# A change to a kernel

A Trainium2 kernel in raw Bass. Each change is traced through the code before it is run; then its result is given, and at the end why.

## The inputs

From the reference program:

~~~python
D_MODEL = 1024
BATCH = 1
SEQ = 256
DEPTH = 2
CTX_LEN = 256
GRID_W = 64
HEAD_DIM = 64
N_GROUPS = 4
GROUP_W = D_MODEL // N_GROUPS
MIX_W = N_GROUPS * GROUP_W
HEADS_PER_GROUP = GROUP_W // HEAD_DIM
CHUNK = 128
DIFF_D = HEAD_DIM // 2
NA_ROWS = 8
NA_COLS = 16
NA_QCOLS = 16
NA_KCOLS = 32
N_EXPERTS = 16
EXPERT_FF = D_MODEL
CAPACITY_FACTOR = 2
ROPE_BASE = 10000.0
EPS = 1e-6
DIFF_Q_BLOCK = 128
A_END = 2 * GROUP_W
B_END = A_END + GROUP_W
C_END = B_END + 3 * GROUP_W
IN_W = C_END + 3 * GROUP_W
N_MIXERS = 2
N_LRU_LAYERS = (DEPTH + 1) // 2
N_POOL_LAYERS = DEPTH // 2
D_FF = 11 * D_MODEL // 4
D_RNN = 5 * D_MODEL // 4
LRU_HEADS = 16
LRU_HEAD_DIM = D_RNN // LRU_HEADS
CONV_WIDTH = 4
LRU_C = 8.0
POOL_WINDOWS = (2, 4, 8, 16)
POOL_GROUPS = len(POOL_WINDOWS)
POOL_GROUP_DIM = D_MODEL // POOL_GROUPS
PLE_DIM = 256
RMS_EPS = 1e-6
_drawn_inputs = setup_inputs
def setup_inputs(seed=0):
    out = dict(first_inputs(seed))
    for name, value in second_inputs(seed + 1).items():
        if name != "x":
            out[name + "_2"] = value
    return out
def setup_inputs(seed=0):
    import zlib
    import numpy as np
    out = dict(_drawn_inputs(seed))
    spreads = {}
    factors = {'norm1_g': 5.895,
     'norm2_g': 5.801,
     'head_out_g': 4.436,
     'sgu_b': 199.858,
     'diff_qn_g': 8.0,
     'diff_kn_g': 8.0,
     'diff_lambda': 3.467,
     'na_qn_g': 8.0,
     'na_kn_g': 8.0,
     'na_rpb': 8.0,
     'lru_conv_b_2': 167.872,
     'lru_b_a_2': 200.0,
     'lru_b_x_2': 200.0,
     'pool_b_2': 56.217,
     'ple_norm_2': 194.432,
     'ffn1_norm_2': 8.0,
     'mix_norm_2': 5.462,
     'lru_w_a_2': 41.592,
     'lru_w_x_2': 23.392,
     'lru_a_param_2': 37.936,
     'pool_scale_2': 6.268,
     'ffn2_norm_2': 8.0,
     'lru_w_in_2': 8.0,
     'lru_conv_w_2': 8.0,
     'lru_w_out_2': 8.0,
     'ple_w_gate_2': 2.841}
    for name, (base, spread) in spreads.items():
        noise = np.random.default_rng([zlib.crc32(name.encode()), seed]).standard_normal(out[name].shape)
        drawn = base * np.exp(spread * noise) if base else spread * noise
        out[name] = jnp.asarray(drawn.astype(out[name].dtype))
    for name, factor in factors.items():
        out[name] = (out[name] * factor).astype(out[name].dtype)
    return out
~~~

## The kernel

This version passes the check below. Parts that the changes do not touch are left out, as marked.

~~~python
from contextlib import ExitStack
import math
import numpy as np
import concourse.bass as bass
from concourse import mybir
F32 = mybir.dt.float32
F32R = mybir.dt.float32r
BF16 = mybir.dt.bfloat16
ALU = mybir.AluOpType
ACT = mybir.ActivationFunctionType
AX = mybir.AxisListType.X
P = 128
D = 1024
KT = D // P
N = 256
# ... lines 16 to 20 left out
DIFF = HEAD // 2
GRID_W = 64
NA_ROWS, NA_COLS = 8, 16
EXPERTS = 16
CAP = 2 * N // EXPERTS
D_FF = 11 * D // 4
FT = D_FF // P
# ... lines 28 to 42 left out
CONST = {"ident": P, "slot_row": CAP, "slot_col": 1, "band_c": P // DIFF, "band_d": P // HEAD, "cos": 4 * DIFF, "sin": 4 * DIFF}
# ... lines 44 to 47 left out
    at = 0
# ... lines 49 to 61 left out
COUNTS = {
# ... lines 63 to 71 left out
    "h_turned": 8, "h_tok_lead": 8, "h_tok_rest": 8,
    "aff": 1, "aff_turned": 1, "slots": 1, "slots_turned": 1, "spread_rows": 2, "spread": 2, "aff_copied": 2,
    "gather_ready": 2, "scatter_ready": 2, "gathered": 16, "picked_act": 8, "picked_dve": 8,
    "exp_silu": 16, "exp_hid": 16, "exp_turned": 16, "exp_hid_t": 16, "o_act": 16, "o_dve": 16,
    "moe_out": 32, "moe_added": 32,
}
def before(name, layer):
    return COUNTS[name] * layer
# ... lines 80 to 89 left out
def build(nc, dram, out_t):
    ctx = ExitStack()
    with ctx:
# ... lines 93 to 95 left out
        def sem(name):
            if name not in sems:
                sems[name] = ctx.enter_context(nc.semaphore(name))
            return sems[name]
# ... lines 100 to 110 left out
        router_sb = sb("router_sb", [P, LAYERS, KT, EXPERTS])
# ... lines 112 to 123 left out
        ps = ctx.enter_context(nc.psum_tensor("ps", [P, 8, 512], F32))
        def part(lo, hi):
            return arena[:, lo:hi]
        ycat = part(0, 4096).rearrange("p (t f) -> p t f", t=4)
        gated = part(4096, 6144).rearrange("p (t f) -> p t f", t=4)
        uv = part(4096, 6144).rearrange("p (t c w f) -> p t c w f", t=4, c=2, w=2)
        qk_c = part(6144, 8192).rearrange("p (t f) -> p t f", t=4)
        expo = part(4096, 7168).rearrange("p (b f) -> p b f", b=6)
        q_band = part(7168, 8192).rearrange("p (b f) -> p b f", b=8)
        qk_d = part(8192, 10240).rearrange("p (t f) -> p t f", t=4)
        vals = part(10240, 12288).rearrange("p (t f) -> p t f", t=4)
        fourier_in = part(12288, 13312).rearrange("p (c f) -> p c f", c=2)
        w_t = part(12288, 13312).rearrange("p (b k f) -> p b k f", b=2, k=4)
        qk_t = part(13312, 15360).rearrange("p (b f) -> p b f", b=4)
        sgu_t = part(15360, 15872).rearrange("p (h f) -> p h f", h=HEADS)
        ada_rows = part(15872, 16384)
        sq_c = sq_d = sq_v = swapped = part(13312, 15360)
        rstd = part(4096, 4608)
        in_lead, out_lead = h_buf_r, h_buf_r
        in_exact = part(0, 4096).rearrange("p (k t) -> p k t", k=KT)
        in_rest, out_rest = (arena_r[:, a:a + 4096].rearrange("p (k t) -> p k t", k=KT) for a in (0, 4096))
        h_flat = h_buf[:, :, :].rearrange("p k t -> p (k t)")
        rel_bias = h_flat[:, 0:2048].rearrange("p (q h f) -> p q h f", q=2, h=HEADS)
        att = h_flat[:, 2048:2048 + ATT_W]
        y_sq = att[:, columns(ATT, "cos_n").start:columns(ATT, "sin_n").stop]
        logits_t = part(2560, 3072)
# ... lines 150 to 156 stand in the diff
        o_lat, o_ctx = part(6144, 7168), part(7168, 8192)
        scatter = part(8192, 10240).rearrange("p (s g t) -> p s g t", s=2, g=4)
        gather = arena_r[:, 14336:16384].rearrange("p (t e s) -> p t e s", t=4, e=EXPERTS)
        hid_exp, hid_exp_t = h_flat[:, 2048:2560], h_flat[:, 2560:3072]
        h_lead, h_rest = h_buf_r[:, :, 0:N], h_buf_r[:, :, N:2 * N]
        rstd2 = part(0, 256)
        silu_f = part(512, 1536).rearrange("p (f t) -> p f t", f=4)
        hid_f = part(1536, 2560).rearrange("p (f t) -> p f t", f=4)
        hid_lead, hid_rest = (arena_r[:, a:a + 1024].rearrange("p (f t) -> p f t", f=4) for a in (512, 1536))
        l_gate = part(2560, 5120).rearrange("p (o t) -> p o t", o=RT)
        l_pad = part(5120, 5120 + RT * 260).rearrange("p (o t) -> p o t", o=RT)
        l_a = part(5120, 7680).rearrange("p (o t) -> p o t", o=RT)
        l_x = part(7760, 10320).rearrange("p (o t) -> p o t", o=RT)
        l_r = part(10320, 12880).rearrange("p (o t) -> p o t", o=RT)
        l_i = part(12880, 15440).rearrange("p (o t) -> p o t", o=RT)
        y_lead, y_rest = (arena_r[:, a:a + RT * N].rearrange("p (o t) -> p o t", o=RT) for a in (12880, 2560))
        pool_a = part(2560, 4608).rearrange("p (k t) -> p k t", k=KT)
        pool_b = part(4608, 6656).rearrange("p (k t) -> p k t", k=KT)
        pool_u = part(6656, 8704).rearrange("p (k t) -> p k t", k=KT)
        pool_y = part(9728, 11776).rearrange("p (k t) -> p k t", k=KT)
        pool_inv = part(8704, 9728).rearrange("p (g t) -> p g t", g=4)
        ident = const[:, columns(CONST, "ident")]
        slot_row = const[:, columns(CONST, "slot_row")]
        slot_col = const[:, columns(CONST, "slot_col")]
        mix_ss = small[:, 0:112]
        c_max, c_den = small[:, 112:144], small[:, 144:176]
        d_max, d_den = small[:, 176:192], small[:, 192:208]
        y_ss = small[:, 208:272]
        logit = small[:, 320:384]
        Y_PIECES = [(GROUP * i, HEADS, 4 * HEADS * i) for i in range(4)]
        r_max, r_sum = small[:, 384:388], small[:, 388:392]
        lam_tmp = small[:, 392:456]
        lam_sum, neg_lam = small[:, 456:458], small[:, 458:459]
        pool_bias = small[:, 460:468]
# ... lines 191 to 204 stand in the diff
        norms += [(N, 1, False)] * (4 * LAYERS + 1)
        def in_halves(i):
            return i >= 2 * LAYERS and i not in (POOL_NORM, LAST_NORM)
        scaled_before = [sum(KT * s for j, (_, s, _) in enumerate(norms[:i]) if not in_halves(j))
                         for i in range(len(norms) + 1)]
        shifted_before = [sum(KT * s for _, s, sh in norms[:i] if sh) for i in range(len(norms) + 1)]
        NORM_END = scaled_before[-1]
        weights_used = sem("weights_used")
        slot_loaded = [sem(f"slot_loaded{i}") for i in range(SLOTS)]
        chunk_at = {}
        loads, halved = [], []
        def stream(key, *chunks):
            chunk_at[key] = len(loads)
            for dmas, floats in chunks:
                loads.append(dmas)
                halved.append(floats)
        PLAIN, HALVED = (1, 0), (1, SLOT)
        for l in range(LAYERS):
            if l == 0:
                stream(("ada", 0), *[PLAIN] * 4)
            stream(("w_in", l), HALVED, HALVED, HALVED, (2, SLOT), (1, KT * GROUP))
            if l == 0:
                for step in range(1, 5):
                    stream(("ada", step), *[PLAIN] * 4)
            stream(("w_out", l), HALVED, HALVED)
            if l == 0:
                stream(("ada", 5), *[PLAIN] * 4)
            stream(("experts", l), *[PLAIN] * 6 * EXPERTS)
        GROUPS = [min(4, FT - f) for f in range(0, FT, 4)]
        FFN_CHUNKS = [(1, D * g) for g in GROUPS[:-1] for _ in range(3)] + [(2, 2 * D * GROUPS[-1]), (1, D * GROUPS[-1])]
        FFN_BANKS = 2 * len(GROUPS)
# ... lines 236 to 248 left out
        last_user, at = {}, 0
# ... lines 250 to 264 left out
        def halve_lead(act, n, it=None):
# ... lines 266 to 269 left out
            act.activation(halves(n)[0][:, 0:halved[n]], slot(n)[:, 0:halved[n]], ACT.Copy).then_inc(sem("chunk_lead"), 1)
# ... lines 271 to 281 left out
        def _(sp):
# ... lines 283 to 312 left out
            for l in range(LAYERS):
# ... lines 314 to 331 left out
                for e in range(EXPERTS):
# ... lines 333 to 358 left out
        def _(pool):
            for l in range(LAYERS):
                if l > 0:
                    pool.wait_ge(sem("qk_ready"), 2 + before("qk_ready", l - 1))
                    pool.wait_ge(sem("sgu_done"), 1 + before("sgu_done", l - 1))
                    pool.wait_ge(sem("moe_added"), LAST_GROUP + KT + before("moe_added", l - 1))
# ... lines 365 to 421 left out
        def squares(i):
            return part(0, 4096).rearrange("p (k t) -> p k t", k=KT) if i < 4 else \
                part(2560, 4608).rearrange("p (k t) -> p k t", k=KT)
# ... lines 425 to 449 left out
        def norm_squares_lead(act, i, gain, added):
            name, start, tiles = added
            for k in range(0, KT, 2):
                act.wait_ge(sem(name), start + (k + 1) // tiles + 1)
                act.activation(squares(i)[:, k:k + 2, :], x_res[:, k:k + 2, 0:N], ACT.Square).then_inc(sem("norm_squares"), 2)
                for j in (k, k + 1):
                    act.activation(h_lead[:, j, :], x_res[:, j, 0:N], ACT.Copy, scale=gain(j)).then_inc(sem("norm_led"), 1)
# ... lines 457 to 509 left out
        def norm_tile(eng, i, k):
            _, streams, shifted = norms[i]
# ... lines 512 to 514 left out
            name, done = ("norm_shifted", shifted_before) if shifted else ("norm_scaled", scaled_before)
            eng.wait_ge(sem(name), done[i] + (k + 1) * streams)
        SC = GROUP // P
        @block.tensor
        def _(pe):
# ... lines 520 to 528 left out
            def half_cols(pair, lo, hi):
                return pair[0][:, lo:hi], pair[1][:, lo:hi]
# ... lines 531 to 560 left out
            def projection(l):
# ... lines 562 to 564 left out
                for j, (c, t, lo, width, engine) in enumerate(jobs):
# ... lines 566 to 573 left out
                    for k in range(KT):
# ... lines 575 to 582 left out
                        elif c == 3:
# ... lines 584 to 626 left out
            def turn_qk(l, which):
                src = (qk_c, qk_d)[which]
                if which == 0:
                    for engine in ("act", "dve"):
                        pe.wait_ge(sem(f"proj_read_{engine}"), sum(j[4] == engine for j in proj_jobs(l)) + before(f"proj_read_{engine}", l))
                pe.wait_ge(sem("qk_ready"), which + 1 + before("qk_ready", l))
# ... lines 633 to 741 left out
            def route(l):
                tiles = 4 if l == 0 else 2
                streams = tiles // 2
                rows_ = 48 if l == 0 else 16
                for k in range(KT):
                    norm_tile(pe, 2 * l + 1, k)
                    mm = pe.matmul(ps[0:EXPERTS, 5, 0:P * tiles], router_sb[:, l, k, :], h_buf[:, k, 0:P * tiles],
                                   start=k == 0, stop=k == KT - 1)
                mm.then_inc(sem("logits"), 1)
                for j in range(2 * tiles):
                    half, t = divmod(j, tiles)
                    if j >= 4:
                        pe.wait_ge(sem("h_tok_rest"), j - 3 + before("h_tok_rest", l))
                    for k in range(4):
                        mm = pe.transpose(ps[:, 1 + j % 4, P * k:P * k + P], h_buf[:, 4 * half + k, P * t:P * t + P], ident)
                    mm.then_inc(sem("h_turned"), 1)
                    if j == 1:
                        pe.wait_ge(sem("logits_copied"), 1 + before("logits_copied", l))
                        for t in range(tiles):
                            mm = pe.transpose(ps[:, 0, EXPERTS * t:EXPERTS * t + EXPERTS],
                                              logits_t[0:EXPERTS, P * t:P * t + P], ident[0:EXPERTS, 0:EXPERTS])
                        mm.then_inc(sem("logits_turned"), 1)
                if l == 0:
                    ada_turn(5)
                pe.wait_ge(sem("aff"), 1 + before("aff", l))
                for t in range(tiles):
                    mm = pe.transpose(ps[0:EXPERTS, 0, P * t:P * t + P], logit[:, EXPERTS * t:EXPERTS * t + EXPERTS], ident)
                mm.then_inc(sem("aff_turned"), 1)
                pe.wait_ge(sem("slots"), 1 + before("slots", l))
                for a in range(2):
                    mm = pe.transpose(ps[:, 0, 48 * a:48 * a + rows_], slot_id[0:rows_, P * a:P * a + P],
                                      ident[0:rows_, 0:rows_])
                mm.then_inc(sem("slots_turned"), 1)
# ... lines 775 to 800 stand in the diff
                if s:
                    pe.wait_ge(sem("scatter_ready"), s + before("scatter_ready", l))
                for g in range(4):
                    mm = pe.matmul(ps[:, 4 + g, :], expand[:, P * g:P * g + P],
                                   spread_rows[0:64, s, :, :].rearrange("p w t -> p (w t)"), start=True, stop=True)
                mm.then_inc(sem("spread"), 1)
            def scatter_group(l, g):
                streams = 2 if l == 0 else 1
                pe.wait_ge(sem("o_act"), 4 * g + 4 + before("o_act", l))
                pe.wait_ge(sem("o_dve"), 4 * g + 4 + before("o_dve", l))
                for d in range(KT):
                    if KT * g + d >= 4:
                        pe.wait_ge(sem("moe_added"), KT * g + d - 3 + before("moe_added", l))
                    for s in range(streams):
                        mm = pe.matmul(ps[:, 4 + d % 4, N * s:N * s + N], (o_lat, o_ctx)[s][:, P * d:P * d + P],
                                       scatter[:, s, g, :], start=True, stop=True)
                    mm.then_inc(sem("moe_out"), 1)
            def experts(l):
                m = 2 * CAP if l == 0 else CAP
                streams = m // CAP
                hid_t = hid_exp_t[:, 0:8 * m].rearrange("p (j h m) -> p j h m", j=4, h=2)
# ... lines 822 to 831 stand in the diff
                            if k % 4 == 0:
                                chunk(c)
                            if k == 0 and which == 0 and e:
                                pe.wait_ge(sem("exp_silu"), e + before("exp_silu", l))
                            if k == 0 and which == 1 and e:
                                pe.wait_ge(sem("exp_hid"), e + before("exp_hid", l))
                            for half in range(2):
                                at = D * (k % 4) + 512 * half
                                mm = pe.matmul(ps[half * m:half * m + m, which, :], xe[:, k, :], slot(c)[:, at:at + 512],
# ... lines 841 to 852 stand in the diff
                    mm.then_inc(sem("exp_turned"), 1)
                    pe.wait_ge(sem("exp_hid_t"), e + 1 + before("exp_hid_t", l))
                    if e:
                        pe.wait_ge(sem("o_act"), e + before("o_act", l))
                        pe.wait_ge(sem("o_dve"), e + before("o_dve", l))
                    for k in range(KT):
                        c = n + 4 + k // 4
                        if k % 4 == 0:
                            chunk(c)
                        for half in range(2):
                            at = D * (k % 4) + 512 * half
                            mm = pe.matmul(ps[half * m:half * m + m, 3, :], hid_t[:, k % 4, k // 4, :], slot(c)[:, at:at + 512],
                                           start=k == 0, stop=k == KT - 1)
                        if k % 4 == 3:
                            mm.then_inc(weights_used, 1)
                scatter_group(l, 3)
            def ffn_group(i, norm, n, it, step, tiles):
                width = P * tiles
                last = step + tiles == FT
                size = tiles // 2
                for which in range(2):
                    c, start = (n, D * tiles * which) if last else (n + which, 0)
                    if start == 0:
                        halved_chunk(c, it)
                    w = halves(c)
                    for f in range(tiles):
                        if which and f == size:
                            pe.wait_ge(sem("norm_std"), norm + 1)
                        bank = ((1, 2), (3, 0))[which][f // size]
                        lo = N * (f % size)
                        for k in range(KT):
                            if step == 0 and f == 0 and which == 0:
# ... lines 885 to 888 left out
                        if f % size == size - 1:
                            mm.then_inc(sem(("ffn_gate", "ffn_up")[which]), 1)
                    if which or not last:
# ... lines 892 to 919 left out
            def lru(norm):
# ... lines 921 to 942 left out
                for o in range(RT):
# ... lines 944 to 947 left out
                    for which in range(2):
                        for i in mine:
                            mm = pe.matmul(ps[:, 3 + o % 4, N * which:N * which + N],
                                           slot(n + 3 + which)[:, P * i:P * i + P],
# ... lines 952 to 988 left out
            def pooling():
                n = chunk_at["pool", 0]
                chunk(n)
                for d in range(KT):
                    g, half = divmod(d, 2)
# ... lines 994 to 997 left out
                    for k in range(2):
                        at = GROUP * (2 * g + k) + P * half
                        mm = pe.matmul(ps[:, 4 + d // 2, N * half:N * half + N], slot(n)[:, at:at + P],
                                       pool_u[:, 2 * g + k, :], start=k == 0, stop=k == 1)
                    if half:
# ... lines 1003 to 1075 left out
        def _(act):
# ... lines 1077 to 1081 left out
            def ada_group(step):
                act.wait_ge(weights_used, chunk_at["ada", step] + 4)
                act.activation(ada_rows, ps[:, 7, :], ACT.Copy).then_inc(sem("ada_rows"), 1)
            def projection(l, chunks):
                for j, (c, t, lo, width, engine) in enumerate(proj_jobs(l)):
# ... lines 1087 to 1091 left out
                    elif c < 2:
                        ins = act.activation((qk_c, qk_d)[c][:, t, lo:lo + width], ps[:, j % 6, 0:width], ACT.Copy)
                    else:
                        tokens = 2 * N if l == 0 else N
                        ins = act.activation(fourier_in[:, t, 0:tokens], ps[:, j % 6, 0:tokens], ACT.Copy)
                    ins.then_inc(sem("proj_read_act"), 1)
            def mix_std(lo, hi, width):
                act.activation(mix_ss[:, lo:hi], mix_ss[:, lo:hi], ACT.Sqrt, bias=eps_col[:, 0:1], scale=1.0 / width)\
                    .then_inc(sem("mix_std"), 1)
            def qk_stats(l):
# ... lines 1102 to 1112 left out
                for w in range(2):
                    act.activation(dst[:, :, w, :], src[:, :, 1 - w, :], ACT.Copy).then_inc(sem("c_swapped"), 1)
# ... lines 1115 to 1122 left out
            def read_fourier_uv(l):
                for t in range(4 if l == 0 else 2):
# ... lines 1125 to 1127 left out
                    act.activation(uv_flat[:, t, :], ps[:, t, :], ACT.Copy).then_inc(sem("uv_ready"), 1)
            uv_flat = part(4096, 6144).rearrange("p (t f) -> p t f", t=4)
            def read_qk_t(l, which):
                for b in (0, 2):
                    act.wait_ge(sem("qk_turned"), 4 * which + b + 1 + before("qk_turned", l))
                    width = 512 if l == 0 or b >= 2 else N
                    act.activation(qk_t[:, b, 0:width], ps[:, b, 0:width], ACT.Copy).then_inc(sem("qk_t_act"), 1)
            def attention_c(l):
# ... lines 1136 to 1148 left out
                for u, (q, h) in enumerate(todo):
# ... lines 1150 to 1153 left out
                    act.activation(w_t[:, u % 2, 0:width // P, :].rearrange("p k f -> p (k f)"), ps[:, 6, 0:width],
                                   ACT.Copy).then_inc(sem("c_wt"), 1)
                    if u + 3 < len(todo):
                        softmax(u + 3)
            def attention_d(l):
# ... lines 1159 to 1167 left out
                for u in range(len(todo)):
# ... lines 1169 to 1180 left out
                    act.activation(w_t[:, u % 2, 0:width // P, :].rearrange("p k f -> p (k f)"), ps[:, 4 + u % 2, 0:width],
                                   ACT.Copy).then_inc(sem("d_wt"), 1)
            def y_squares(l, piece):
# ... lines 1184 to 1188 left out
                elif piece == 2:
                    act.wait_ge(sem("c_out"), tiles + before("c_out", l))
                elif piece == 3:
# ... lines 1192 to 1194 left out
            def y_std(l, piece):
                tiles = 4 if l == 0 else 2
                _, heads, at = Y_PIECES[piece]
                act.wait_ge(sem("y_sums"), piece + 1 + before("y_sums", l))
                ss = y_ss[:, at:at + heads * tiles]
                act.activation(ss, ss, ACT.Sqrt, bias=eps_col[:, 0:1], scale=1.0 / HEAD).then_inc(sem("y_std"), 1)
            def merge(l):
                tiles = 4 if l == 0 else 2
                for k in range(KT):
                    act.wait_ge(sem("y_turned"), k + 1 + before("y_turned", l))
                    act.activation(out_lead[:, k, 0:P * tiles], ps[:, k % 6, 0:P * tiles], ACT.Copy,
                                   scale=head_gain(l)[:, k:k + 1]).then_inc(sem("y_t"), 1)
                halve_lead(act, chunk_at["w_out", l] + 1)
            def route(l):
                tiles = 4 if l == 0 else 2
                act.wait_ge(sem("logits"), 1 + before("logits", l))
                act.activation(logits_t[0:EXPERTS, 0:P * tiles], ps[0:EXPERTS, 5, 0:P * tiles], ACT.Copy)\
                    .then_inc(sem("logits_copied"), 1)
                for j in range(2 * tiles):
                    half, t = divmod(j, tiles)
                    act.wait_ge(sem("h_turned"), j + 1 + before("h_turned", l))
                    act.activation(h_tok[:, t, 512 * half:512 * half + 512], ps[:, 1 + j % 4, :], ACT.Copy)\
                        .then_inc(sem("h_tok_lead"), 1)
                    if j == tiles - 1:
                        act.wait_ge(sem("logits_shifted"), 1 + before("logits_shifted", l))
# ... lines 1220 to 1230 stand in the diff
                act.wait_ge(sem("spread_rows"), streams + before("spread_rows", l))
                for e in range(EXPERTS):
                    g, j = divmod(e, 4)
# ... lines 1234 to 1249 stand in the diff
            def ffn_group(i, n, it, step, tiles, following):
                per = 4 * it if it is not None else 0
                done, size = FFN_BANKS * i + step // 2, tiles // 2
                halve_lead(act, n + 2 if tiles == 4 else n + 1, it)
                for b in range(2):
                    act.wait_ge(sem("ffn_gate_scaled"), per + (done + b + 1))
                    gates = silu_f[:, size * b:size * b + size, :]
                    act.activation(gates, gates, ACT.Silu).then_inc(sem("ffn_silu"), 1)
                for b in range(2):
                    act.wait_ge(sem("ffn_hid"), per + (done + b + 1))
                    act.activation(hid_lead[:, size * b:size * b + size, :], hid_f[:, size * b:size * b + size, :], ACT.Copy)\
                        .then_inc(sem("ffn_led"), 1)
                    if b < len(following):
                        halve_lead(act, following[b], it)
            def ffn(i, following):
                n = chunk_at["ffn", i]
                halve_lead(act, n + 1)
                with act.Fori(0, FT // 8) as it:
                    ffn_group(i, n, it, 0, 4, (n + 3, n + 4))
                    ffn_group(i, n + 3, it, 4, 4, (n + 6, n + 7))
                at = FT // 8 * 8
                n += 3 * at // 4
                ffn_group(i, n, None, at, 4, (n + 3,))
                ffn_group(i, n + 3, None, at + 4, 2, (following,))
            def lru():
# ... lines 1275 to 1303 left out
                for o in range(RT):
                    act.wait_ge(sem("lru_out"), o + 1)
                    act.activation(y_lead[:, o, :], l_gate[:, o, :], ACT.Copy).then_inc(sem("lru_led"), 1)
# ... lines 1307 to 1330 left out
            for l in range(LAYERS):
                norm_squares(act, 2 * l, ("moe_added", LAST_GROUP + before("moe_added", l - 1), 1) if l else ("x_loaded", 15, KT))
# ... lines 1333 to 1375 left out
            for l in range(LAYERS):
                i = 4 + 4 * l
                norm_squares_lead(act, i, norm_gain("ffn1_norm", l),
                                  ("ple_added", KT * (l - 1), 1) if l else ("moe_added", LAST_GROUP + before("moe_added", 1), 1))
# ... lines 1380 to 1399 left out
        def _(dve):
# ... lines 1401 to 1410 left out
            def ada_group(step):
                l, i = divmod(step, 3)
# ... lines 1413 to 1422 left out
            def gains(l, which):
                dst, at, name = ((gain1, KT, "norm1_g"), (gain2, 4 * KT, "norm2_g"))[which]
# ... lines 1425 to 1511 left out
            def read_qk_t(l, which):
                for b in (1, 3):
                    dve.wait_ge(sem("qk_turned"), 4 * which + b + 1 + before("qk_turned", l))
# ... lines 1515 to 1602 left out
            def add_gated(l, produced, added, at, banks, first, streams):
                for d in range(KT):
                    dve.wait_ge(sem(produced), d + 1 + before(produced, l))
                    for s in range(streams):
                        x = x_res[:, d, N * s:N * s + N]
                        ins = dve.scalar_tensor_tensor(x, ps[:, first + d % banks, N * s:N * s + N],
                                                       mod[:, l, at + d, s:s + 1], x, ALU.mult, ALU.add)
                    ins.then_inc(sem(added), 1)
            def route(l):
                tiles = 4 if l == 0 else 2
                streams = tiles // 2
                rows_ = 48 if l == 0 else 16
                raw = ps[:, 0, 0:EXPERTS * tiles].rearrange("p (t e) -> p t e", t=tiles)
                lg = logit[:, 0:EXPERTS * tiles].rearrange("p (t e) -> p t e", t=tiles)
                for j in range(2 * tiles):
                    half, t = divmod(j, tiles)
                    dve.wait_ge(sem("h_tok_lead"), j + 1 + before("h_tok_lead", l))
                    dve.tensor_tensor(h_tok_rest[half][:, t, :], ps[:, 1 + j % 4, :], h_tok[:, t, 512 * half:512 * half + 512],
                                      ALU.subtract).then_inc(sem("h_tok_rest"), 1)
                    if j == 1:
                        dve.wait_ge(sem("logits_turned"), 1 + before("logits_turned", l))
                        link(dve.tensor_reduce(r_max[:, 0:tiles], raw, AX, ALU.max))
                        dve.tensor_tensor(lg, raw, bc(r_max[:, 0:tiles], EXPERTS), ALU.subtract).then_inc(sem("logits_shifted"), 1)
                    if j == tiles:
                        dve.wait_ge(sem("logits_exp"), 1 + before("logits_exp", l))
                        link(dve.tensor_reduce(r_sum[:, 0:tiles], lg, AX, ALU.add))
                        link(dve.reciprocal(r_sum[:, 0:tiles], r_sum[:, 0:tiles]))
                        dve.tensor_tensor(lg, lg, bc(r_sum[:, 0:tiles], EXPERTS), ALU.mult).then_inc(sem("aff"), 1)
                if l == 0:
                    ada_group(5)
                dve.wait_ge(sem("aff_turned"), 1 + before("aff_turned", l))
                if l == 0:
                    link(dve.memset(aff_t[0:48, :], 0.0))
                for s in range(streams):
                    link(dve.tensor_copy(aff_t[32 * s:32 * s + EXPERTS, :], ps[0:EXPERTS, 0, N * s:N * s + N]))
                src = aff_t
                for r in range(CAP // 8):
                    link(dve.max(top8[0:rows_, :], src[0:rows_, :]))
                    link(dve.match_replace(work[0:rows_, :], top8[0:rows_, :], src[0:rows_, :], -1.0))
                    src = work
                link(dve.tensor_scalar(slot_id[0:rows_, :], work[0:rows_, :], -1.0, None, ALU.is_equal))
                link(dve.tensor_scalar(work[0:rows_, :], work[0:rows_, :], 0.0, 1.0, ALU.mult, ALU.add))
                link(dve.tensor_tensor_scan(cum[0:rows_, :], work[0:rows_, :], slot_id[0:rows_, :], 0.0, ALU.mult, ALU.add))
                dve.tensor_tensor(slot_id[0:rows_, :], cum[0:rows_, :], slot_id[0:rows_, :], ALU.mult).then_inc(sem("slots"), 1)
                dve.wait_ge(sem("slots_turned"), 1 + before("slots_turned", l))
                turned = ps[:, 0, 0:96].rearrange("p (a r) -> p a r", a=2)
# ... lines 1649 to 1655 stand in the diff
                    ins.then_inc(sem("gather_ready"), 1)
                for s in range(streams):
                    aff, rows_of = aff_t[32 * s:32 * s + EXPERTS, :], spread_rows[:, s, :, :]
                    link(dve.tensor_copy(rows_of[0:64, :, :], zeros[0:64, :].rearrange("p (w t) -> p w t", w=2)))
                    link(dve.tensor_copy(rows_of[0:EXPERTS, 0, :], aff))
                    link(dve.tensor_copy(rows_of[0:EXPERTS, 1, :], slot_id[32 * s:32 * s + EXPERTS, :]))
# ... lines 1662 to 1672 stand in the diff
                    ins = dve.scalar_tensor_tensor(scatter[:, s, g, :], ps[:, 4 + g, N:2 * N], slot_col, aff_bc[:, g, :],
                                                   ALU.is_equal, ALU.mult)
                ins.then_inc(sem("scatter_ready"), 1)
            def moe_add(l, g):
                for d in range(KT):
                    dve.wait_ge(sem("moe_out"), KT * g + d + 1 + before("moe_out", l))
                    for s in range(2 if l == 0 else 1):
                        x = x_res[:, d, N * s:N * s + N]
                        ins = dve.scalar_tensor_tensor(x, ps[:, 4 + d % 4, N * s:N * s + N], mod[:, l, 5 * KT + d, s:s + 1], x,
                                                       ALU.mult, ALU.add)
                    ins.then_inc(sem("moe_added"), 1)
            def experts(l):
                m = 2 * CAP if l == 0 else CAP
                streams = m // CAP
# ... lines 1687 to 1703 stand in the diff
                    ins.then_inc(sem("o_dve"), 1)
                moe_add(l, 3)
            def ffn_group(i, n, it, step, tiles, following):
                per = 4 * it if it is not None else 0
                done, size = FFN_BANKS * i + step // 2, tiles // 2
                halve_rest(dve, n + 2 if tiles == 4 else n + 1, it)
                def bank(b):
                    return ps[:, b, 0:N * size].rearrange("p (f t) -> p f t", f=size)
                factors = bc_mid(rstd2, size)
                for b in range(2):
                    dve.wait_ge(sem("ffn_gate"), per + (done + b + 1))
                    dve.tensor_tensor(silu_f[:, size * b:size * b + size, :], bank(1 + b),
                                      factors, ALU.mult).then_inc(sem("ffn_gate_scaled"), 1)
                for b in range(2):
                    mine = slice(size * b, size * b + size)
                    dve.wait_ge(sem("ffn_up"), per + (done + b + 1))
                    dve.tensor_tensor(hid_f[:, mine, :], bank((3, 0)[b]),
                                      factors, ALU.mult).then_inc(sem("ffn_up_scaled"), 1)
                    dve.wait_ge(sem("ffn_up_scaled"), per + (done + b + 1))
                    dve.wait_ge(sem("ffn_silu"), per + (done + b + 1))
                    dve.tensor_tensor(hid_f[:, mine, :], silu_f[:, mine, :], hid_f[:, mine, :], ALU.mult)\
                        .then_inc(sem("ffn_hid"), 1)
                    dve.wait_ge(sem("ffn_led"), per + (done + b + 1))
                    dve.tensor_tensor(hid_rest[:, mine, :], hid_f[:, mine, :], hid_lead[:, mine, :], ALU.subtract)\
                        .then_inc(sem("ffn_halved"), 1)
# ... lines 1729 to 1825 left out
            def pooling(gain):
# ... lines 1827 to 1831 left out
                def double(src, g, lo, hi):
                    back, dst = POOLS[g] // 2, (pool_a, pool_b)[g % 2]
                    dve.tensor_copy(dst[:, lo:hi, 0:back], src[:, lo:hi, 0:back])
                    link(dve.tensor_tensor(dst[:, lo:hi, back:N], src[:, lo:hi, back:N], src[:, lo:hi, 0:N - back], ALU.add))
# ... lines 1836 to 1935 left out
def host_constants():
    f = np.float32
    tok = np.arange(N)
    const = {
        "ident": np.eye(P, dtype=f),
        "slot_row": np.broadcast_to(np.arange(1, CAP + 1, dtype=f), (P, CAP)),
        "slot_col": (np.arange(P) % CAP + 1).astype(f)[:, None],
# ... lines 1943 to 1945 left out
    half = DIFF // 2
    inv = (1.0 / (10000.0 ** (np.arange(0, half, 2, dtype=f) / f(half)))).astype(f)
# ... lines 1948 to 1969 left out
    expand = np.zeros((64, 4, 4, CAP), f)
    for e in range(EXPERTS):
# ... lines 1972 to 1980 left out
def host_layout(a):
# ... lines 1982 to 1994 left out
    def by_partition(w):
        return w.reshape(LAYERS, EXPERTS, 2, 4, P, -1).transpose(0, 1, 2, 4, 3, 5).reshape(-1)
# ... lines 1997 to 2002 left out
    def cols(w, lo, hi):
        return w[:, lo:hi].reshape(-1, P, hi - lo).transpose(1, 0, 2)
    def krows(w, lo, hi):
        return w[lo * P:hi * P].reshape(hi - lo, P, -1).transpose(1, 0, 2)
    def in_order(pieces):
        return np.concatenate([np.ravel(a) for a in pieces])
    def ffn_pieces(i):
        l, which = divmod(i, 2)
        gate, up, down = (a[f"ffn{which + 1}_w_{w}_2"][l] for w in ("gate", "up", "down"))
        for lo in range(0, FT, 4):
            hi = min(lo + 4, FT)
            yield from (cols(gate, lo * P, hi * P), cols(up, lo * P, hi * P), krows(down, lo, hi))
# ... lines 2015 to 2026 left out
    row, col = np.divmod(np.arange(N), GRID_W)
# ... lines 2028 to 2031 left out
    router = a["router_w"].reshape(LAYERS, KT, P, EXPERTS).transpose(2, 0, 1, 3).reshape(P, -1)
    return {
# ... lines 2034 to 2038 left out
        "w_in": in_order(cols(a["w_in"][l], GROUP * lo, GROUP * hi) for l in range(LAYERS) for lo, hi in W_IN),
# ... lines 2040 to 2057 left out
~~~

## The check

Each version is built for the chip and then run in the instruction-level simulator with its race detector on. The run must end, and the outputs must be finite and agree with the reference within bounds. A version can fail by a data race, a semaphore race, a deadlock, NaN or inf, wrong values, a read of memory that it has not written, or a refusal by the build. The simulator fills memory that was never written with NaN and refuses most reads of bytes that still belong to an earlier tile. The race detector takes semaphore waits and drains, with what follows from them, as order. Queue order serves between TensorE's matmuls and transposes, except in the row-tile case below; on another engine it does not order a compute instruction's write after an earlier compute instruction's read, whatever the distance. It also counts as data races, when nothing orders them, two engines on one PSUM bank and 32-partition quadrant, reads included; two matmuls from different row tiles of one tiling mode into one bank and quadrant; and two Pool instructions in which different Q7 cores both read or both write the same 16 partitions, the cores being counted from each operand's start partition. A wait on an engine's compute instruction covers its earlier compute instructions. Most reads of SBUF or PSUM bytes last written under another tensor's name are refused, padding included.

## Change 1, to the kernel above

~~~diff
--- before.py
+++ after.py
@@ -150,7 +150,7 @@
         aff_t, work, slot_id, cum = (h_flat[:, a:a + N] for a in range(2048, 3072, N))
         h_flat_r = h_buf_r[:, :, :].rearrange("p k t -> p (k t)")
         spread_rows = h_flat_r[:, 3072:4096].rearrange("p (s w t) -> p s w t", s=2, w=2)
-        aff_bc = part(2048, 3072).rearrange("p (g t) -> p g t", g=4)
+        aff_bc = part(6144, 7168).rearrange("p (g t) -> p g t", g=4)
         expand_in = part(8192, 8704)[0:64, :]
         h_tok = arena_r[:, 10240:14336].rearrange("p (t f) -> p t f", t=4)
         h_tok_rest = [a.rearrange("p (t f) -> p t f", t=4) for a in (arena_r[:, 4096:6144], h_flat_r[:, 0:2048])]
@@ -191,14 +191,13 @@
         lru_s = [sb(f"lru_s{i}", [P, RT]) for i in range(6)]
         slot_tokens = sb("slot_tokens", [P, 4, EXPERTS])
         top8 = sb("top8", [P, 8])
-        def picked_of(l, g):
+        def picked_of(l):
             m = 2 * CAP if l == 0 else CAP
-            at = 2048 * (g % 2)
-            return part(at, at + 4 * KT * m).rearrange("p (e k m) -> p e k m", e=4, k=KT)
-        def picked_bank(l, g, b):
-            s, half = divmod(b, 2)
-            out = picked_of(l, g).rearrange("p e k m -> p k e m")[:, 4 * half:4 * half + 4, :, CAP * s:CAP * s + CAP]
-            return out, ps[:, 4 + b, :].rearrange("p (k e s) -> p k e s", k=4, e=4)
+            return part(0, 8 * KT * m).rearrange("p (e k m) -> p e k m", e=8, k=KT)
+        def picked_bank(l, b):
+            s, pair = divmod(b, 4)
+            out = picked_of(l).rearrange("p e k m -> p k e m")[:, 2 * pair:2 * pair + 2, :, CAP * s:CAP * s + CAP]
+            return out, ps[:, 4 + pair, :].rearrange("p (k e s) -> p k e s", k=2, e=8)
         norms = []
         for l in range(LAYERS):
             norms += [(2 * N, 2, False), (2 * N, 2, True) if l == 0 else (N, 1, True)]
@@ -775,26 +774,30 @@
                 pe.wait_ge(sem("h_tok_rest"), 2 * tiles + before("h_tok_rest", l))
                 if l == 0:
                     pe.wait_ge(sem("ada_mod"), 6)
-                gather_group(l, 0)
-            def gather_group(l, g):
+                gather_half(l, 0)
+            def gather_half(l, half):
                 streams = 2 if l == 0 else 1
-                pe.wait_ge(sem("gather_ready"), min(g + 1, 2) + before("gather_ready", l))
-                if g == 1:
-                    pe.wait_ge(sem("scatter_ready"), streams + before("scatter_ready", l))
-                elif g > 1:
-                    pe.wait_ge(sem("moe_added"), KT * (g - 1) + before("moe_added", l))
-                for r in range(KT * streams):
-                    s, k = divmod(r, KT)
-                    at = P * (k % 4)
-                    for a in range(2):
-                        t = 2 * s + a
-                        one_hot = gather[:, t, 4 * g:4 * g + 4, :].rearrange("p e s -> p (e s)")
-                        pe.matmul(ps[:, 4 + r // 4, at:at + P], h_tok[:, t, P * k:P * k + P], one_hot,
-                                  start=a == 0, stop=False)
-                        mm = pe.matmul(ps[:, 4 + r // 4, at:at + P], h_tok_rest[k // 4][:, t, at:at + P], one_hot,
-                                       start=False, stop=a == 1)
-                    if r % 4 == 3:
-                        mm.then_inc(sem("gathered"), 1)
+                banks = 4 * streams
+                pe.wait_ge(sem("gather_ready"), half + 1 + before("gather_ready", l))
+                if half:
+                    pe.wait_ge(sem("moe_added"), KT + before("moe_added", l))
+                for b in range(banks):
+                    s, pair = divmod(b, 4)
+                    if s:
+                        done = (banks * half + b - 4) // 2 + 1
+                        name = ("picked_act", "picked_dve")[b % 2]
+                        pe.wait_ge(sem(name), done + before(name, l))
+                    for i in range(2):
+                        k = 2 * pair + i
+                        at = P * (k % 4)
+                        for a in range(2):
+                            t = 2 * s + a
+                            one_hot = gather[:, t, 8 * half:8 * half + 8, :].rearrange("p e s -> p (e s)")
+                            pe.matmul(ps[:, 4 + pair, N * i:N * i + N], h_tok[:, t, P * k:P * k + P], one_hot,
+                                      start=a == 0, stop=False)
+                            mm = pe.matmul(ps[:, 4 + pair, N * i:N * i + N], h_tok_rest[k // 4][:, t, at:at + P], one_hot,
+                                           start=False, stop=a == 1)
+                    mm.then_inc(sem("gathered"), 1)
             def spread_group(l, s):
                 pe.wait_ge(sem("expand_ready"), 1)
                 pe.wait_ge(sem("spread_rows"), s + 1 + before("spread_rows", l))
@@ -822,10 +825,10 @@
                 for e in range(EXPERTS):
                     g, j = divmod(e, 4)
                     n = chunk_at["experts", l] + 6 * e
-                    if j == 0:
-                        pe.wait_ge(sem("picked_act"), streams * (g + 1) + before("picked_act", l))
-                        pe.wait_ge(sem("picked_dve"), streams * (g + 1) + before("picked_dve", l))
-                    xe = picked_of(l, g)[:, j, :, :]
+                    if e % 8 == 0:
+                        pe.wait_ge(sem("picked_act"), 2 * streams * (e // 8 + 1) + before("picked_act", l))
+                        pe.wait_ge(sem("picked_dve"), 2 * streams * (e // 8 + 1) + before("picked_dve", l))
+                    xe = picked_of(l)[:, e % 8, :, :]
                     for which in range(2):
                         for k in range(KT):
                             c = n + 2 * which + k // 4
@@ -841,12 +844,12 @@
                                                start=k == 0, stop=k == KT - 1)
                             if k % 4 == 3:
                                 mm.then_inc(weights_used, 1)
+                        if e == 0 and which < streams:
+                            spread_group(l, which)
                     if j == 0 and g:
                         scatter_group(l, g - 1)
-                    if g == 0 and j < streams:
-                        spread_group(l, j)
-                    if j == 2 and g < 3:
-                        gather_group(l, g + 1)
+                    if e == 7:
+                        gather_half(l, 1)
                     pe.wait_ge(sem("exp_hid"), e + 1 + before("exp_hid", l))
                     for b in range(4):
                         mm = pe.transpose(ps[:, 2, P * b:P * b + P], hid_exp[:, P * b:P * b + P], ident)
@@ -1220,11 +1223,11 @@
                         act.activation(logit[:, 0:EXPERTS * tiles], logit[:, 0:EXPERTS * tiles], ACT.Exp)\
                             .then_inc(sem("logits_exp"), 1)
                 pick(l, 0)
-            def pick(l, g):
-                streams = 2 if l == 0 else 1
-                for b in range(0, 2 * streams, 2):
-                    act.wait_ge(sem("gathered"), 2 * streams * g + b + 1 + before("gathered", l))
-                    act.activation(*picked_bank(l, g, b), ACT.Copy).then_inc(sem("picked_act"), 1)
+            def pick(l, half):
+                banks = 8 if l == 0 else 4
+                for b in range(0, banks, 2):
+                    act.wait_ge(sem("gathered"), banks * half + b + 1 + before("gathered", l))
+                    act.activation(*picked_bank(l, b), ACT.Copy).then_inc(sem("picked_act"), 1)
             def experts(l):
                 m = 2 * CAP if l == 0 else CAP
                 streams = m // CAP
@@ -1234,16 +1237,18 @@
                     first = chunk_at["experts", l] + 6 * e
                     act.wait_ge(weights_used, first + 2)
                     act.activation(hid_exp[0:2 * m, :], ps[0:2 * m, 0, :], ACT.Silu).then_inc(sem("exp_silu"), 1)
-                    if g == 0 and j < streams:
-                        act.wait_ge(sem("spread"), j + 1 + before("spread", l))
-                        act.activation(aff_bc, ps[:, 4:8, 0:N], ACT.Copy).then_inc(sem("aff_copied"), 1)
-                    if j == 2 and g < 3:
-                        pick(l, g + 1)
+                    if e == 0:
+                        for s in range(streams):
+                            act.wait_ge(sem("spread"), s + 1 + before("spread", l))
+                            act.activation(aff_bc, ps[:, 4:8, 0:N], ACT.Copy).then_inc(sem("aff_copied"), 1)
+                    if e == 7:
+                        pick(l, 1)
                     act.wait_ge(sem("exp_turned"), e + 1 + before("exp_turned", l))
                     turned = ps[:, 2, :].rearrange("p (b m) -> p b m", b=4)[:, :, 0:2 * m]
                     act.activation(hid_exp_t[:, 0:8 * m].rearrange("p (b m) -> p b m", b=4), turned, ACT.Copy)\
                         .then_inc(sem("exp_hid_t"), 1)
                     act.wait_ge(weights_used, first + 6)
+                    act.wait_ge(sem("scatter_ready"), streams + before("scatter_ready", l))
                     for s in range(streams):
                         ins = act.activation((o_lat, o_ctx)[s][32 * j:32 * j + 32, 0:512], ps[32 * s:32 * s + 32, 3, :], ACT.Copy)
                     ins.then_inc(sem("o_act"), 1)
@@ -1649,7 +1654,7 @@
                 for s in range(streams):
                     ins = dve.tensor_copy(slot_tokens[:, 2 * s:2 * s + 2, :], turned[:, :, 32 * s:32 * s + EXPERTS])
                     link(ins)
-                for lo, hi in ((0, 4), (4, EXPERTS)):
+                for lo, hi in ((0, 8), (8, EXPERTS)):
                     for t in range(tiles):
                         ins = dve.tensor_tensor(gather[:, t, lo:hi, :], bc(slot_tokens[:, t, lo:hi], CAP),
                                                 bc_mid(slot_row, hi - lo), ALU.is_equal)
@@ -1662,11 +1667,11 @@
                     dve.tensor_tensor(rows_of[32:32 + EXPERTS, 0, :], aff, rows_of[0:EXPERTS, 0, :], ALU.subtract)\
                         .then_inc(sem("spread_rows"), 1)
                 pick(l, 0)
-            def pick(l, g):
-                streams = 2 if l == 0 else 1
-                for b in range(1, 2 * streams, 2):
-                    dve.wait_ge(sem("gathered"), 2 * streams * g + b + 1 + before("gathered", l))
-                    dve.tensor_copy(*picked_bank(l, g, b)).then_inc(sem("picked_dve"), 1)
+            def pick(l, half):
+                banks = 8 if l == 0 else 4
+                for b in range(1, banks, 2):
+                    dve.wait_ge(sem("gathered"), banks * half + b + 1 + before("gathered", l))
+                    dve.tensor_copy(*picked_bank(l, b)).then_inc(sem("picked_dve"), 1)
             def spread_out(l, s):
                 dve.wait_ge(sem("aff_copied"), s + 1 + before("aff_copied", l))
                 for g in range(4):
@@ -1687,17 +1692,20 @@
                 for e in range(EXPERTS):
                     g, j = divmod(e, 4)
                     first = chunk_at["experts", l] + 6 * e
+                    if e == 0:
+                        spread_out(l, 0)
                     dve.wait_ge(sem("exp_silu"), e + 1 + before("exp_silu", l))
                     dve.wait_ge(weights_used, first + 4)
                     hid = hid_exp[0:2 * m, :]
                     dve.tensor_tensor(hid, hid, ps[0:2 * m, 1, :], ALU.mult).then_inc(sem("exp_hid"), 1)
                     if j == 0 and g:
                         moe_add(l, g - 1)
-                    if g == 0 and j < streams:
-                        spread_out(l, j)
-                    if j == 2 and g < 3:
-                        pick(l, g + 1)
+                    if e == 0 and streams == 2:
+                        spread_out(l, 1)
+                    if e == 7:
+                        pick(l, 1)
                     dve.wait_ge(weights_used, first + 6)
+                    dve.wait_ge(sem("scatter_ready"), streams + before("scatter_ready", l))
                     for s in range(streams):
                         ins = dve.tensor_copy((o_lat, o_ctx)[s][32 * j:32 * j + 32, 512:1024],
                                               ps[m + 32 * s:m + 32 * s + 32, 3, :])
~~~

### Trace

1. Hunks in order.
 - `aff_bc` moves from floats 2048:3072 to 6144:7168, the bytes of `o_lat`.
 - `picked_of(l)` becomes one buffer for eight experts. `picked_bank(l, b)` maps b to stream `s`, `pair`, and bank 4+pair as 2 k × 8 e × 32.
 - PE `gather_half` replaces `gather_group`, with new `picked_act`/`picked_dve` waits when `s` is 1.
 - PE experts: picks are awaited at e%8==0, `spread_group(l, which)` sits inside the `which` loop at e=0, and `gather_half(l, 1)` is at e=7.
 - ACT: `pick` by halves, both `aff_bc` copies at e=0, and a new `scatter_ready` wait before the `o` copies.
 - DVE: the `gather` build is split 0:8 and 8:16, `pick` goes by halves, `spread_out` moves, and a `scatter_ready` wait is added.

2. Sizes. CAP = 2·256/16 = 32. Layer 0 has m = 64, so 8·8·64 = 4096 floats, `part(0, 4096)`. Layer 1 has m = 32 and takes 2048. `h_tok_rest[0]` starts at 4096, so the buffer ends exactly below it. The old `aff_bc` at 2048:3072 would lie inside, but it has moved. `logits_t` (2560:3072) is read by the PE transposes that raise `logits_turned`. Those precede the gather in PE order, and both pickers wait on `gathered`, so they write after that read.

3. Does pick 0, which now writes 2048:4096 earlier than before, hit an older ACT or DVE access? PE has waited `h_tok_rest`, 2·tiles (after all `h_tok_lead`), and `gather_ready`, so earlier ACT and DVE work on these bytes lies behind `gathered`. The norm squares sat there too, but their sums were needed before `norm_tile` could pass. Closed.

4. Gather geometry. `one_hot` has 8·32 = 256 columns. Output is `ps[:, 4+pair, N*i:N*i+N]`, i = 0 and 1, so 512 fp32, one bank. k = 2·pair+i covers 0..7, and `at = P*(k%4)` with `h_tok_rest[k//4]` selects the matching lower part. For i=1, `start` clears the whole bank's written bits. The Trainium skill's page on PSUM says such a clear touches bits and not data. The i=0 group has already issued its four matmuls, so no open sum is lost.
 - Source view `(k e s)` with k=2, e=8 matches that column order. The destination is `[P, 2, 8, 32]` at k = 2·pair and m offset 32·s. Eight banks in layer 0 fill every element of 4096, and four in layer 1 fill 2048, so `xe` reads nothing unwritten.

5. Bank reuse within a half, layer 0. b=4: done = 0//2+1 = 1, `picked_act`, the read of b=0. b=5: 1, `picked_dve`, the read of b=1. b=6 and b=7: 2 each, the reads of b=2 and b=3. Half 1: b=4 gives 8//2+1 = 5, b=7 gives 11//2+1 = 6; each engine had four picks in half 0, so 5 and 6 are the right reads. ACT reads banks 4 and 6, DVE 5 and 7, so these two never share a bank.

6. Counts against COUNTS. `gathered`: 8·2 = 16 in layer 0. `picked_act` and `picked_dve`: 4·2 = 8 each. Both match the constants used by `before`. Layer 1 makes 8 and 4, the same totals as the old code. ACT waits in half 1 are 9, 11, 13, 15; DVE's are 10, 12, 14, 16. The PE wait at e=0 is 4 (layer 1: 8+2), at e=8 it is 8 (layer 1: 8+4). All are reachable.

7. First gather's banks 4..7. Layer 1 now also uses 6 and 7. Bank 4's turned tokens are covered by `h_tok_rest`, bank 5's logits by `logits_copied`, bank 7's ada by `ada_mod` ≥ 6. The norm bank's lines are left out. Its readers feed the scaled tiles, and PE passes `norm_tile` for every k, so nothing printed leaves a reader open.

8. Can e=0 deadlock in layer 0? PE: gate, `spread_group(0,0)`, up, `spread_group(0,1)` waiting `scatter_ready` ≥ 1, then `exp_hid` ≥ 1. ACT: silu, wait `spread` 1, copy, wait `spread` 2, copy. DVE: `spread_out(0)` waits `aff_copied` 1, then `exp_silu` and weights, `exp_hid`, then `spread_out(1)` waits `aff_copied` 2.
 - Trip: gate → silu → copy 1 → `spread_out(0)` → `scatter_ready` 1 → `spread` 2 → copy 2. `exp_hid` needs only silu, up and the finished `spread_out(0)`. No edge points back. Layer 1 has one stream: `scatter_ready` reaches 2+1 = 3.

9. Accesses around the spread. Banks 4..7 are free because PE waited for all picks at e=0. DVE reads columns N:2N only after `aff_copied`, so ACT's read of the same banks is complete. The second spread overwrites them only after `scatter_ready` 1. Is `aff_bc` overwritten while DVE still reads stream 0? ACT's second copy waits `spread` 2, which PE raises only after `scatter_ready` 1. That chain orders it.

10. `aff_bc` against `o_lat`. ACT writes `o_lat[0:32, 0:512]` and DVE writes 512:1024 at e=0. Both now wait `scatter_ready` ≥ streams + before, 2 in layer 0 and 3 in layer 1, raised by the last `spread_out` instruction. DVE's own write after read therefore has a semaphore as well. In layer 1, `aff_bc` overwrites layer 0's `o_lat`, whose PE reads precede the `spread` increment. Its last layer 0 writers are behind `o_act` and `o_dve`. In layer 0, `out_rest` and `qk_c`, among the earlier tenants, are consumed by PE before the spread too.

11. `hid_exp` shares bytes with `aff_t` and `work`. ACT's silu follows its `spread_rows` wait, and DVE's multiply follows `exp_silu`. PE's read of `spread_rows` (3072:4096) is disjoint from `hid_exp_t` (2560:3072). `scatter` over `expand_in` is behind `expand_ready` and `spread`.

12. e=7. PE runs gate and up of expert 7, the last readers of half 0, then `gather_half(l, 1)`. `moe_added` ≥ 8 is met by DVE's `moe_add(0)` at e=4, fed by `scatter_group(0)` at PE e=4, so banks 4..7 are drained. Picks overwrite `picked` only after `gathered` 9 and up, hence after PE's reads. ACT picks after silu 8, DVE after `exp_hid` 8, and PE waits `exp_hid` 8 after the gather: no cycle.

13. The removed g==1 wait on `scatter_ready` is implied by `moe_added`. At e=8 PE waits for all picks before `scatter_group(1)` reuses banks 4..7, whose own `moe_added` ≥ 5 wait would not cover them. `scatter` itself is ordered before PE by `o_dve` ≥ 4. ACT's `o_lat` writes at e=4 wait `first + 6`, after scatter 0's reads.

14. SP and Pool lines that reuse `h_flat` are left out. The last gather now ends earlier (e=7 instead of e=10) and totals are unchanged, so waits on those totals keep their meaning. Operands are legal: ACT and DVE read PSUM in fp32 and write SBUF, with three free dimensions as before.

15. Weighing: no printed line leaves an access open, a count short, or a cycle. The riskiest new access is `o_lat` written over `aff_bc`, closed by `act.wait_ge(sem("scatter_ready"), streams + before("scatter_ready", l))` and its DVE twin. What remains is unseen tenants of 2048:4096 and 6144:7168. The forecast is a pass.

Verdict before the run: it passes the check (chance of passing: 89 in 100).

### Result

The version passed the check. It also gave the right result on a Trainium2 chip.

## Why change 1 passed

A near version failed with a data race:

~~~text
RaceCondition: Single-core race (core 0)
WRITE(arena) without proper synchronization with prior op READ(arena) which is DVE instruction #399, but this WRITE is only synchronized with DVE instructions through #396.
Prior Instruction I-14197 : DVE TensorScalarPtr out=[dt.float32@arena_set+9728:[[16384, 128], [1, 256]]] in=[dt.float32@ps_set+3328:[[4096, 128], [1, 256]], dt.float32@const_set+160:[[423, 128], [1, 1]], dt.float32@arena_set+6656:[[16384, 128], [1, 256]]] op0=AluOpType.is_equal reverse0=False op1=AluOpType.mult reverse1=False apply_transpose=False is_tensor_scalar_addr=False is_scalar_tensor_tensor=True is_tensor_tensor_scan=False negate_second_output=False 
[cut]
~~~

From that version to this one:

~~~diff
--- before.py
+++ after.py
@@ -1249,4 +1249,5 @@
                         .then_inc(sem("exp_hid_t"), 1)
                     act.wait_ge(weights_used, first + 6)
+                    act.wait_ge(sem("scatter_ready"), streams + before("scatter_ready", l))
                     for s in range(streams):
                         ins = act.activation((o_lat, o_ctx)[s][32 * j:32 * j + 32, 0:512], ps[32 * s:32 * s + 32, 3, :], ACT.Copy)
@@ -1705,4 +1706,5 @@
                         pick(l, 1)
                     dve.wait_ge(weights_used, first + 6)
+                    dve.wait_ge(sem("scatter_ready"), streams + before("scatter_ready", l))
                     for s in range(streams):
                         ins = dve.tensor_copy((o_lat, o_ctx)[s][32 * j:32 * j + 32, 512:1024],
~~~

The easiest place to break is `aff_bc`, moved to `part(6144, 7168)`, exactly the bytes of `o_lat`. At e=0 the expert output is copied there while `spread_out(l, 1)` may still be reading it. In both engines, `wait_ge(sem("scatter_ready"), streams + before("scatter_ready", l))` closes this: the last `spread_out` instruction raises the count to 2 in layer 0 and 3 in layer 1.

The near version lacked both waits. Its prior read starts at arena+6656, 256 floats: `aff_bc[:, 2, :]`. Its output at 9728 is `scatter[:, 1, 2, :]`, so it is the third instruction of `spread_out(l, 1)`. The message does not print the writer. The write to `o_lat` columns 512:1024 starts at 6656, while ACT's columns 0:512 end there, so the pair is likely DVE's own `tensor_copy`. Coverage through #396 fits the `exp_hid` multiply, which comes just before the four instructions of that call. `weights_used` at `first + 6` follows from `exp_hid`, not from the spread reads.

The deciding rule is the checker's: outside TensorE, queue order does not order a compute instruction's write after an earlier compute instruction's read. ACT's write to columns 0:512 also had no wait on those reads; whether it alone is reported was not run.

The trace in hindsight. The forecast was right. Step 10 decided it: it placed `aff_bc` on `o_lat`, gave the thresholds 2 and 3, and noted that DVE's own write after read needs the semaphore too. Recounted: `done` of 5 and 6 in half 1, `gathered` 16 and picks 8 in layer 0, 8 and 4 in layer 1, and the `moe_added` wait of 5 for `scatter_group(1)`. Step 7 rested on left-out lines for the norm bank, and step 14 for the SP and Pool reuse of `h_flat`. The pass settles both for the checker, along with the unseen tenants of 2048:4096 and 6144:7168.

To carry over. When a buffer is moved onto bytes that a later step of the same loop trip writes, check that every writer, the reading engine included, is ordered after the last read by a semaphore wait that covers it or by a drain. A wait met by the instruction just before those reads does not cover them.
